# Re-timing the planned work of the dilated and sparse attention stages beside the gate-projection matmul stream, with a new PSUM bank split and plan logging

A Trainium2 kernel in Tile, reviewed for correctness before it was run.

## The reference

~~~python
import math
import jax
import jax.numpy as jnp
from jax import lax
import numpy as np
D_MODEL = 4096
BATCH = 1
SEQ = 256
DEPTH = 1
HEAD_DIM = 128
N_HEADS = D_MODEL // HEAD_DIM
N_HEADS_A = N_HEADS // 2
N_HEADS_B = N_HEADS - N_HEADS_A
D_A = N_HEADS_A * HEAD_DIM
D_B = N_HEADS_B * HEAD_DIM
D_MIX = D_A + D_B
DILATED_PATTERNS = ((128, 1), (512, 4), (2048, 16))
Q_BLOCK = 128
NSA_KV_HEADS = 2
NSA_GROUP = N_HEADS_B // NSA_KV_HEADS
D_KV_B = NSA_KV_HEADS * HEAD_DIM
CMP_BLOCK = 32
CMP_STRIDE = 16
CMP_HIDDEN = 2 * HEAD_DIM
SLC_BLOCK = 64
SLC_TOP = 16
SLC_LOCAL = 2
WIN_B = 512
NORM_EPS = 1e-6
kernel_name = 'hybrid_dilated_nsa_block'
def _in_widths():
    return (D_A, D_A, D_A, D_A, D_B, D_KV_B, D_KV_B, D_KV_B, D_KV_B, D_KV_B, D_KV_B, D_B,
            3 * N_HEADS_B)
def _split_points():
    w = _in_widths()
    return [sum(w[:i + 1]) for i in range(len(w) - 1)]
def _alibi_slopes(n):
    return jnp.exp2(-8.0 * jnp.arange(1, n + 1, dtype=jnp.float32) / n)
def _rmsnorm(x, g):
    xf = x.astype(jnp.float32)
    y = xf * lax.rsqrt(jnp.mean(xf * xf, axis=-1, keepdims=True) + NORM_EPS)
    return (y * g.astype(jnp.float32)).astype(x.dtype)
def _masked_softmax(scores, valid):
    s = jnp.where(valid, scores, -jnp.inf)
    m = jnp.max(s, axis=-1, keepdims=True)
    m = jnp.where(jnp.isfinite(m), m, 0.0)
    e = jnp.exp(s - m)
    den = jnp.sum(e, axis=-1, keepdims=True)
    den = jnp.where(den > 0, den, 1.0)
    return e / den, (m + jnp.log(den))[..., 0]
def _dilated_branch(q, k, v, window, dilation, slopes):
    B, S, H, hd = q.shape
    L = S // dilation
    W = window // dilation
    nb = -(-L // W)
    Lp = nb * W
    def sub(t, front):
        t = t.reshape(B, L, dilation, H, hd).transpose(0, 2, 1, 3, 4)
        return jnp.pad(t, ((0, 0), (0, 0), (front, Lp - L), (0, 0), (0, 0)))
    qb = sub(q, 0).reshape(B, dilation, nb, W, H, hd)
    def band(t):
        tp = sub(t, W).reshape(B, dilation, nb + 1, W, H, hd)
        return jnp.concatenate([tp[:, :, :-1], tp[:, :, 1:]], axis=3)
    kb, vb = band(k), band(v)
    scores = jnp.einsum('brnqhd,brnkhd->brnhqk', qb, kb)
    dist = W + jnp.arange(W)[:, None] - jnp.arange(2 * W)[None, :]
    key_idx = (jnp.arange(nb)[:, None] - 1) * W + jnp.arange(2 * W)[None, :]
    valid = ((dist >= 0) & (dist <= W))[None] & (key_idx >= 0)[:, None, :]
    scores = scores - slopes[:, None, None] * (dilation * dist).astype(jnp.float32)
    p, lse = _masked_softmax(scores, valid[None, None, :, None])
    o = jnp.einsum('brnhqk,brnkhd->brnqhd', p, vb)
    o = o.reshape(B, dilation, Lp, H, hd)[:, :, :L].transpose(0, 2, 1, 3, 4).reshape(B, S, H, hd)
    lse = lse.transpose(0, 1, 2, 4, 3).reshape(B, dilation, Lp, H)[:, :, :L]
    lse = lse.transpose(0, 2, 1, 3).reshape(B, S, H)
    return o, lse
def _dilated_mixture(q, k, v, slopes):
    outs, lses = [], []
    for window, dilation in DILATED_PATTERNS:
        o, l = _dilated_branch(q, k, v, window, dilation, slopes)
        outs.append(o)
        lses.append(l)
    w = jax.nn.softmax(jnp.stack(lses, axis=0), axis=0)
    return jnp.einsum('ibsh,ibshd->bshd', w, jnp.stack(outs, axis=0))
def _compress(t, pe, w1, w2):
    B, S, G, hd = t.shape
    n_c = (S - CMP_BLOCK) // CMP_STRIDE + 1
    idx = jnp.arange(n_c)[:, None] * CMP_STRIDE + jnp.arange(CMP_BLOCK)[None, :]
    blocks = t[:, idx] + pe.astype(jnp.float32)[None, None, :, None, :]
    flat = blocks.transpose(0, 1, 3, 2, 4).reshape(B, n_c, G, CMP_BLOCK * hd)
    return jax.nn.gelu(flat @ w1) @ w2
def _nsa(q, kc, vc, ks, vs, kw, vw, gates, slopes, k_pe, k_w1, k_w2, v_pe, v_w1, v_w2):
    B, S, H, hd = q.shape
    G, R = NSA_KV_HEADS, NSA_GROUP
    kcmp = _compress(kc, k_pe, k_w1, k_w2)
    vcmp = _compress(vc, v_pe, v_w1, v_w2)
    n_c = kcmp.shape[1]
    c_start = jnp.arange(n_c) * CMP_STRIDE
    c_end = c_start + CMP_BLOCK - 1
    n_s = S // SLC_BLOCK
    top = min(SLC_TOP, n_s)
    blk = jnp.arange(n_s)
    j_start = blk * SLC_BLOCK
    overlap = ((c_start[:, None] < j_start[None, :] + SLC_BLOCK)
               & (c_end[:, None] >= j_start[None, :])).astype(jnp.float32)
    ks_b = ks.reshape(B, n_s, SLC_BLOCK, G, hd).transpose(0, 3, 1, 2, 4)
    vs_b = vs.reshape(B, n_s, SLC_BLOCK, G, hd).transpose(0, 3, 1, 2, 4)
    kw_p = jnp.pad(kw, ((0, 0), (WIN_B, 0), (0, 0), (0, 0)))
    vw_p = jnp.pad(vw, ((0, 0), (WIN_B, 0), (0, 0), (0, 0)))
    qg = q.reshape(B, S, G, R, hd) * (hd ** -0.5)
    gg = gates.reshape(B, S, G, R, 3)
    sl = slopes.reshape(G, R)
    b_ix = jnp.arange(B)[:, None, None, None]
    g_ix = jnp.arange(G)[None, :, None, None]
    def one_block(n):
        t0 = n * Q_BLOCK
        t = t0 + jnp.arange(Q_BLOCK)
        qb = lax.dynamic_slice_in_dim(qg, t0, Q_BLOCK, axis=1)
        dist_c = t[:, None] - c_end[None, :]
        sc = (jnp.einsum('bqgrd,bcgd->bgrqc', qb, kcmp)
              - sl[:, :, None, None] * dist_c.astype(jnp.float32))
        p_c, _ = _masked_softmax(sc, dist_c >= 0)
        o_c = jnp.einsum('bgrqc,bcgd->bqgrd', p_c, vcmp)
        imp = jnp.einsum('bgrqc,cj->bgqj', p_c, overlap)
        cur = (t // SLC_BLOCK)[:, None]
        causal_blk = blk[None, :] <= cur
        forced = (blk[None, :] == 0) | (causal_blk & ((cur - blk[None, :]) < SLC_LOCAL))
        imp = jnp.where(forced, jnp.inf, jnp.where(causal_blk, imp, -jnp.inf))
        vals, idx = lax.top_k(imp, top)
        k_sel = ks_b[b_ix, g_ix, idx]
        v_sel = vs_b[b_ix, g_ix, idx]
        pos_s = idx[..., None] * SLC_BLOCK + jnp.arange(SLC_BLOCK)
        dist_s = (t[:, None, None] - pos_s)[:, :, None]
        valid_s = (vals > -jnp.inf)[:, :, None, :, :, None] & (dist_s >= 0)
        ss = (jnp.einsum('bqgrd,bgqjsd->bgrqjs', qb, k_sel)
              - sl[None, :, :, None, None, None] * dist_s.astype(jnp.float32))
        p_s, _ = _masked_softmax(ss.reshape(B, G, R, Q_BLOCK, top * SLC_BLOCK),
                                 valid_s.reshape(B, G, 1, Q_BLOCK, top * SLC_BLOCK))
        o_s = jnp.einsum('bgrqjs,bgqjsd->bqgrd', p_s.reshape(ss.shape), v_sel)
        kwb = lax.dynamic_slice_in_dim(kw_p, t0, Q_BLOCK + WIN_B, axis=1)
        vwb = lax.dynamic_slice_in_dim(vw_p, t0, Q_BLOCK + WIN_B, axis=1)
        pos_w = t0 - WIN_B + jnp.arange(Q_BLOCK + WIN_B)
        dist_w = t[:, None] - pos_w[None, :]
        valid_w = (dist_w >= 0) & (dist_w < WIN_B) & (pos_w[None, :] >= 0)
        sw = (jnp.einsum('bqgrd,bkgd->bgrqk', qb, kwb)
              - sl[:, :, None, None] * dist_w.astype(jnp.float32))
        p_w, _ = _masked_softmax(sw, valid_w)
        o_w = jnp.einsum('bgrqk,bkgd->bqgrd', p_w, vwb)
        gb = lax.dynamic_slice_in_dim(gg, t0, Q_BLOCK, axis=1)
        return gb[..., 0:1] * o_c + gb[..., 1:2] * o_s + gb[..., 2:3] * o_w
    out = lax.map(one_block, jnp.arange(S // Q_BLOCK))
    return out.transpose(1, 0, 2, 3, 4, 5).reshape(B, S, H * hd)
def setup_inputs(seed: int = 0) -> dict:
    key = jax.random.key(seed)
    ks = jax.random.split(key, 14)
    d_in = sum(_in_widths())
    f = CMP_BLOCK * HEAD_DIM
    nrm = jax.random.normal
    return {
        'x': nrm(ks[0], (BATCH, SEQ, D_MODEL), jnp.float32),
        'norm_g': 1.0 + 0.02 * nrm(ks[1], (DEPTH, D_MODEL), jnp.float32),
        'w_in': nrm(ks[2], (DEPTH, D_MODEL, d_in), jnp.float32) * D_MODEL ** -0.5,
        'cmp_k_pe': 0.1 * nrm(ks[3], (DEPTH, CMP_BLOCK, HEAD_DIM), jnp.float32),
        'cmp_k_w1': nrm(ks[4], (DEPTH, f, CMP_HIDDEN), jnp.float32) * f ** -0.5,
        'cmp_k_w2': nrm(ks[5], (DEPTH, CMP_HIDDEN, HEAD_DIM), jnp.float32) * CMP_HIDDEN ** -0.5,
        'cmp_v_pe': 0.1 * nrm(ks[6], (DEPTH, CMP_BLOCK, HEAD_DIM), jnp.float32),
        'cmp_v_w1': nrm(ks[7], (DEPTH, f, CMP_HIDDEN), jnp.float32) * f ** -0.5,
        'cmp_v_w2': nrm(ks[8], (DEPTH, CMP_HIDDEN, HEAD_DIM), jnp.float32) * CMP_HIDDEN ** -0.5,
        'out_g_a': 1.0 + 0.02 * nrm(ks[9], (DEPTH, D_A), jnp.float32),
        'out_g_b': 1.0 + 0.02 * nrm(ks[10], (DEPTH, D_B), jnp.float32),
        'w_out': nrm(ks[11], (DEPTH, D_MIX, D_MODEL), jnp.float32) * D_MIX ** -0.5,
        'final_g': 1.0 + 0.02 * nrm(ks[12], (D_MODEL,), jnp.float32),
    }
def reference(x, norm_g, w_in, cmp_k_pe, cmp_k_w1, cmp_k_w2, cmp_v_pe, cmp_v_w1, cmp_v_w2,
              out_g_a, out_g_b, w_out, final_g):
    B, S, _ = x.shape
    slopes_a = _alibi_slopes(N_HEADS_A)
    slopes_b = _alibi_slopes(N_HEADS_B)
    def heads(t, n):
        return t.astype(jnp.float32).reshape(B, S, n, HEAD_DIM)
    for l in range(DEPTH):
        h = _rmsnorm(x, norm_g[l])
        proj = h @ w_in[l]
        (q_a, k_a, v_a, z_a, q_b, kc, vc, ksl, vsl, kwn, vwn, z_b, g_b) = jnp.split(
            proj, _split_points(), axis=-1)
        o_a = _dilated_mixture(heads(q_a, N_HEADS_A) * (HEAD_DIM ** -0.5), heads(k_a, N_HEADS_A),
                               heads(v_a, N_HEADS_A), slopes_a).reshape(B, S, D_A)
        gates = jax.nn.sigmoid(g_b.astype(jnp.float32)).reshape(B, S, N_HEADS_B, 3)
        o_b = _nsa(heads(q_b, N_HEADS_B), heads(kc, NSA_KV_HEADS), heads(vc, NSA_KV_HEADS),
                   heads(ksl, NSA_KV_HEADS), heads(vsl, NSA_KV_HEADS),
                   heads(kwn, NSA_KV_HEADS), heads(vwn, NSA_KV_HEADS), gates, slopes_b,
                   cmp_k_pe[l], cmp_k_w1[l], cmp_k_w2[l], cmp_v_pe[l], cmp_v_w1[l], cmp_v_w2[l])
        y_a = _rmsnorm(o_a, out_g_a[l]) * jax.nn.silu(z_a.astype(jnp.float32))
        y_b = _rmsnorm(o_b, out_g_b[l]) * jax.nn.silu(z_b.astype(jnp.float32))
        y = jnp.concatenate([y_a, y_b], axis=-1).astype(x.dtype) @ w_out[l]
        x = x + y.astype(x.dtype)
    return _rmsnorm(x, final_g)
_drawn_inputs = setup_inputs
def setup_inputs(seed=0):
    import zlib
    import numpy as np
    out = dict(_drawn_inputs(seed))
    spreads = {}
    factors = {'norm_g': 3.205,
     'cmp_k_pe': 8.0,
     'out_g_a': 30.867,
     'out_g_b': 32.096,
     'final_g': 8.297,
     'cmp_v_pe': 5.465}
    for name, (base, spread) in spreads.items():
        noise = np.random.default_rng([zlib.crc32(name.encode()), seed]).standard_normal(out[name].shape)
        drawn = base * np.exp(spread * noise) if base else spread * noise
        out[name] = jnp.asarray(drawn.astype(out[name].dtype))
    for name, factor in factors.items():
        out[name] = (out[name] * factor).astype(out[name].dtype)
    return out
~~~

## The kernel before

This version passed the check below.

Parts that the change does not touch are left out, as marked.

~~~python
import heapq
import math
from collections import deque
from contextlib import ExitStack
import numpy as np
import concourse.bass as bass
import concourse.tile as tile
from concourse import mybir
from concourse._compat import with_exitstack
F32 = mybir.dt.float32
F32R = mybir.dt.float32r
BF16 = mybir.dt.bfloat16
AF = mybir.ActivationFunctionType
OP = mybir.AluOpType
AX = mybir.AxisListType
P = 128
SEQ = 256
NT = SEQ // P
DM = 4096
KT = DM // P
HD = 128
NH = 16
DH = NH * HD
CW = 512
G4 = 4
NG = KT // G4
NCHUNK = 26
OUT_AT = [(i * CW, CW) for i in range(7)] + [(7 * CW, CW // 2), (7 * CW + CW // 2, CW // 2)]
W_KW = 22 * CW
W_GATE = 27 * CW
NGATE = 48
NC = 15
CST, CBL = 16, 32
Q = 32
HID = 256
EPS = 1e-6
WARM = 13
NKP = KT // 2
FAST = [1, 0, 1, 1, 0, 1, 1, 0, 1, 1, 0, 1, 0, 1, 0, 0]
FIRST = [0, 0, 1, 0, 1, 1, 0, 1, 1, 0, 1, 1, 0, 1, 1, 0]
SCALE = HD ** -0.5
BIG = 3.0e38
SLOPES = [float(np.exp2(np.float32(-8.0 * (h + 1) / NH))) for h in range(NH)]
SPAN = P + 2 * P
CP = 16
O_W, O_W0, O_C, O_S = 0, P, 2 * P, 2 * P + CP
N_B = O_S + 2 * P
N_B0 = 2 * P + CP
N_TAB = N_B0 + N_B
N_CONST = N_TAB + NH * SPAN + P
# ... lines 51 to 65 left out
def hybrid_trunk(ctx: ExitStack, tc: tile.TileContext, a: dict):
    nc = tc.nc
    PS = bass.MemoryType.PSUM
    def opened(stack, name, bufs, **kw):
        return stack.enter_context(tc.tile_pool(name=name, bufs=bufs, reuse_waits="tile", **kw))
# ... lines 71 to 85 left out
    def rsqrt_mean(out, ss, width):
        t = room["work"].tile(list(out.shape), F32, name="rsq")
        nc.vector.tensor_scalar(t, ss, 1.0 / width, EPS, op0=OP.mult, op1=OP.add)
        nc.gpsimd.tensor_tensor(out, t, nhalf[:, : out.shape[1]], op=OP.pow)
    g_in = cst.tile([P, KT], F32, name="g_in")
    nhalf = cst.tile([P, 2], F32, name="nhalf")
    nc.vector.memset(nhalf, -0.5)
    ones = cst.tile([P, 1], F32, name="ones")
    nc.vector.memset(ones, 1.0)
    ident = cst.tile([P, P], F32, name="ident")
    g_out = cst.tile([P, KT], F32, name="g_out")
    K = {}
    QK = 8
    xh, xl = [], []
    x_raw = {}
    def load_xT(piece):
        q, half = divmod(piece, 2)
        if half == 0:
            xh.append(big.tile([P, QK, SEQ], F32R, name=f"xh{q}", tag="x", bufs=8))
            xl.append(big.tile([P, QK, SEQ], F32R, name=f"xl{q}", tag="x", bufs=8))
        t = x_raw[piece] = room["o"].tile([P, G4, SEQ], F32, name="xp", tag="o", bufs=4)
# ... lines 107 to 119 left out
    ssx = cst.tile([P, NT, 4], F32, name="ssx")
    def load_x_nat(i):
        m, q = divmod(i, 4)
        t = x_nat[i] = room["o"].tile([P, DM // 4], F32, name="xn", tag="o", bufs=4)
# ... lines 124 to 128 left out
    rstd = cst.tile([P, NT], F32, name="rstd")
    def token_rms():
        s = room["work"].tile([P, NT], F32, name="ss")
        nc.vector.reduce_sum(s, ssx, axis=AX.X)
        rsqrt_mean(rstd, s, DM)
        dg = K["dg"] = room["work"].tile([P, NT, P], F32, name="dg", tag="xg")
        for m in range(NT):
            nc.vector.tensor_scalar_mul(dg[:, m], ident, rstd[:, m : m + 1])
        K["full"] = room["work"].tile([P, P], F32, name="full", tag="st")
        nc.vector.memset(K["full"], 1.0)
    def token_rms_rows():
        pr = room["psm"].tile([P, SEQ], F32, name="pr", tag="ps")
        nc.tensor.matmul(pr, K["full"], K["dg"].rearrange("p m t -> p (m t)"), start=True, stop=True)
        rows = K["rows"] = room["work"].tile([P, 1, SEQ], F32, name="rows", bufs=1)
# ... lines 143 to 149 left out
    def sum_blocks(i):
        q, j = divmod(i, 4)
        if j == 0:
            xn[q] = room["o"].tile([P, 4, 2, SEQ], F32, name="xn", tag="o", bufs=4)
        if i % 2 == 0:
            t = x_again[i // 2] = room["work"].tile([P, G4, SEQ], F32, name="xr", tag="xr")
            nc.sync.dma_start(t, a["xT"][i // 2])
        t = x_again[i // 2]
        g = room["work"].tile([P, 2, SEQ], F32, name="xg", tag="xg")
# ... lines 159 to 162 left out
        if FAST[i]:
            a11, a21, a12 = n[:, 0, :P], n[:, 0, P:], n[:, 1, :P]
            a22 = n[:, 1, P:]
            s = room["work"].tile([P, 4, P], F32, name="st", tag="st")
            add_blocks(s, a11, a12, a21, a22)
            sops[i] = s
    def split_sums(i):
        if FAST[i]:
            s = sops[i]
            t = room["sums"].tile([P, 2, 4, P], F32R, name=f"sum{i}")
# ... lines 173 to 196 left out
    chunks = []
    def add_chunk(srcs, width, lhs, done, before=None, pace=0.5):
        chunks.append((width, lhs, done, before, pace))
        n = KT // len(srcs)
# ... lines 201 to 203 left out
    def stage_unit(u):
        src, width, k0, n, c = units[u]
        t = room["stage"].tile([P, n, width], F32, name="w", tag="w")
# ... lines 207 to 215 left out
    def split_unit(u, half):
# ... lines 217 to 219 left out
        h = room["split"].tile([P, n, width], F32R, name="wh", tag="wh")
        l = room["split"].tile([P, n, width], F32R, name="wl", tag="wl")
# ... lines 222 to 230 left out
    LOOK = 2
    def split_held(u, half, i):
        t = staged[u]
        n, width = 4, units[u][1]
        if i < 5:
            hl = room["held"].tile([P, 2, n, width], F32R, name="ehl", tag="ehl", bufs=5)
            h, l = hl[:, 0], hl[:, 1]
        else:
            h = room["split"].tile([P, n, width], F32R, name="eh", tag="wh")
            l = room["split"].tile([P, n, width], F32R, name="el", tag="wl")
# ... lines 241 to 243 left out
    def warm_up():
        idle = room["work"].tile([P, CW], BF16, name="idle", tag="st")
        nc.vector.memset(idle, 0.0)
        warm = room["psm"].tile([P, CW], F32, name="warm", tag="ps")
        for _ in range(WARM):
            nc.tensor.matmul(warm, idle[:, :P], idle, start=True, stop=True)
        first = room["work"].tile([P, 1], F32, name="first", bufs=1)
        nc.scalar.activation(first, ones, AF.Exp)
    def run_stream(begin=None, last=False):
# ... lines 253 to 258 left out
        for i, (u, s) in enumerate(subs):
# ... lines 260 to 292 left out
            if k0 == 0 and s == 0:
                if before:
                    before()
                ps = [room["acc"].tile([P, CW], F32, name="acc", tag="acc") for _ in range(NT)]
# ... lines 297 to 336 left out
    IN_PLACES, IN_BANKS = ("f0", "t", "w", "p", "f1"), ("p6", "p7", "p5", "p4", "p1", "p2", "p3", "e")
    OUT_PLACES, OUT_BANKS = ("f1", "t", "p", "f0", "w"), ("p7", "p1", "p6", "p5", "p4", "p2", "p3", "e")
    def run_pairs(w_src, dcs, lhs_of, sops, begin, places, names, out=False):
# ... lines 340 to 342 left out
        N = len(steps)
# ... lines 344 to 349 left out
        LOADS = 3
        hl = {}
        for x in places:
            if x == "t":
                sums_b = room["pairs"].tile([P, 4, CW], F32, name="bt")
            elif x == "w":
                raw = [room["pairs"].tile([P, 4, CW], F32, name=f"bw{i}") for i in range(LOADS)]
            else:
                hl[x] = room["pairs"].tile([P, 2, 4 if x == "p" else 7, CW], F32R, name="b" + x)
# ... lines 359 to 384 left out
        def put_sums(d, ps, banks):
            dst = [scratch(dcs[d][1][c])[:, m] for c, m in ((0, 0), (1, 0), (0, 1), (1, 1))]
            for b in banks:
                t = room["parts"].tile([P, CW], F32, name="parts", tag="parts", bufs=8)
# ... lines 389 to 396 left out
        def part():
            return room["parts"].tile([P, CW], F32, name="parts", tag="parts", bufs=8)
# ... lines 399 to 429 left out
        for n, (d, i) in enumerate(steps):
            if n % NKP == 0:
                ps = {b: room["banks"].tile([P, CW], F32, name=b) for b in names} if d == 0 else dict(ps)
# ... lines 433 to 453 left out
            else:
                e = n % NKP == NKP - 1
                for bank, row, cols in (("p3", 0, (B12, B22)), ("p2", 0, (B11, B21)), ("p4", 1, (B11, B21)), ("e", 1, (B12, B22))):
                    for col, b in enumerate(cols):
                        product(bank, block(i, row, col), b, e and col == 1)
                if e and d == len(dcs) - 1:
                    return lambda: keep_rest(ps) if out else put_sums(d, ps, ("p3", "p2", "p4", "e"))
                if e:
                    put_sums(d, ps, ("p3", "p2", "p4", "e"))
# ... lines 463 to 468 left out
    def scratch(key, width=CW):
        if key not in scr:
            scr[key] = dram.tile([P, NT, width], F32, name=f"scr_{key}")
        return scr[key]
    def fetch(key, width=CW):
        t = room["zq"].tile([P, NT, width], F32, name="fetched", tag="qk", bufs=2)
        nc.sync.dma_start(t, scratch(key))
        return t
    def evict_away(key, width=CW, normal=False):
        def done(ps):
            t = room["ev"].tile([P, NT, width], F32, name="away", tag="ev", bufs=3)
            for m in range(NT):
                nc.scalar.activation(t[:, m], ps[m][:, :width], AF.Copy, scale=1.0 if normal else rstd[:, m : m + 1])
            nc.sync.dma_start(scratch(key, width), t)
        return done
    o_sb = {}
    def o_tiles(which):
        if which not in o_sb:
            o_sb[which] = [room["o"].tile([P, NT, DH // 2], F32, name=f"o_{which}{q}", tag="o", bufs=4) for q in range(2)]
            o_sb["ss" + which] = cst.tile([P, NT, 4], F32, name="ss" + which)
        return o_sb[which]
    def o_at(which, c0, n):
        q, at = divmod(c0, DH // 2)
        return o_tiles(which)[q][:, :, at : at + n]
    plan = []
    clock = [0.0]
    def at(time, f, *args):
        heapq.heappush(plan, (time, len(planned), f, args))
        planned.append(time)
    planned = []
    def run_next():
        _, _, f, args = heapq.heappop(plan)
        f(*args)
    def run_plan():
        while plan and plan[0][0] <= clock[0]:
            run_next()
    tables = {}
    def load_table(head):
        if head < NH:
            tables[head] = room["work"].tile([P, SPAN], F32, name="table", bufs=2)
            nc.sync.dma_start(tables[head], a["consts"][:, N_TAB + head * SPAN : N_TAB + (head + 1) * SPAN])
    def get(key):
        st[key] = fetch(key, scr[key].shape[-1])
    turning = {}
    def turn_in(key, pair):
        pt = turning[key, pair] = room["psm"].tile([P, 2, NT, P], F32, name="pt", tag="ps")
# ... lines 515 to 518 left out
    def turned_high(key, pair, scale=None):
        if pair == 0 and key[0] == "k":
            hl = room["work"].tile([P, 2, 4, SEQ], F32R, name="kaT", tag="n", bufs=2)
            st["kT"] = hl[:, 0], hl[:, 1]
        elif pair == 0:
            st["qT"] = [room["work"].tile([P, 4, SEQ], F32R, name="qT" + x, tag="qT" + x, bufs=1) for x in "hl"]
# ... lines 525 to 528 left out
    def turned_low(key, pair, scale=None):
# ... lines 530 to 533 left out
        else:
            nc.vector.scalar_tensor_tensor(l, flat, scale, h.bitcast(F32), op0=OP.mult, op1=OP.subtract)
    def plan_turns(when, key, t, scale=None):
        for pair in range(2):
            when(t + pair, turn_in, key, pair)
            when(t + pair + 1, turned_high, key, pair, scale)
            when(t + pair + 2, turned_low, key, pair, scale)
    def values_high(key):
        v = st["v"] = room["work"].tile([P, NT, 4, 2, HD], F32R, name="va", tag="n", bufs=2)
        for m in range(NT):
            nc.scalar.activation(v[:, m, :, 0], st[key][:, m].rearrange("p (j d) -> p j d", j=4), AF.Copy)
    def values_low(key):
        v = st["v"]
        for m in range(NT):
            nc.vector.tensor_sub(v[:, m, :, 1], st[key][:, m].rearrange("p (j d) -> p j d", j=4),
                                 v[:, m, :, 0].bitcast(F32))
    def plan_a(hg, when, following):
        q, k, v = f"q{hg}", f"k{hg}", f"v{hg}"
        plan_turns(when, q, 0, SCALE)
        if hg == 0:
            when(0, values_high, v)
            when(1, values_low, v)
            when(2, get, k)
            when(3, get, following[0])
            plan_turns(when, k, 8)
            when(10.5, get, following[1])
            t0 = 11
        else:
            when(2, get, v)
            plan_turns(when, k, 2)
            when(4, get, following[0])
            when(8, values_high, v)
            when(9, values_low, v)
            when(9.5, get, following[1])
            t0 = 5
        parts = [slice(0, P), slice(P, SPAN)]
        live = {}
        def scores(j):
            qh, ql = st["qT"]
            kh, kl = st["kT"]
            s = live["s", j] = room["psm"].tile([P, SPAN], F32, name="s", tag="ps")
            mm3(s[:, :P], qh[:, j, :P], ql[:, j, :P], kh[:, j, :P], kl[:, j, :P])
            mm3(s[:, P:], qh[:, j, P:], ql[:, j, P:], kh[:, j], kl[:, j])
        def maxima(j):
            n = live["n", j] = room["zq"].tile([P, SPAN], F32, name="n", tag="zt", bufs=4)
            nc.vector.tensor_sub(n, tables.pop(hg * 4 + j), live.pop(("s", j)))
            mn = live["mn", j] = room["work"].tile([P, NT], F32, name="mn", tag="mn", bufs=4)
            for m in range(NT):
                nc.vector.tensor_reduce(mn[:, m : m + 1], n[:, parts[m]], axis=AX.X, op=OP.min)
            load_table(hg * 4 + j + 2)
        def weights(j):
            n, mn = live["n", j], live.pop(("mn", j))
            den = live["den", j] = room["work"].tile([P, NT], F32, name="den", tag="den", bufs=4)
# ... lines 587 to 589 left out
        def turn(j):
            n = live.pop(("n", j))
            pt = live["pt", j] = room["psm"].tile([P, SPAN], F32, name="pt", tag="ps")
# ... lines 593 to 595 left out
        def high(j):
            h = live["h", j] = room["work"].tile([P, CW], F32R, name="pah", tag="pTh", bufs=2)
            nc.scalar.activation(h[:, :SPAN], live["pt", j], AF.Copy)
        def low(j):
            l = live["l", j] = room["work"].tile([P, CW], F32R, name="pal", tag="pTl", bufs=2)
            nc.vector.tensor_sub(l[:, :SPAN], live.pop(("pt", j)), live["h", j][:, :SPAN].bitcast(F32))
        def values(j):
            ph, pl = live.pop(("h", j)), live.pop(("l", j))
            po = live["po", j] = room["pso"].tile([P, NT, 2, HD], F32, name="po", tag="po")
            for m, blocks in enumerate([[(0, 0)], [(P, 0), (2 * P, 1)]]):
                out = po[:, m].rearrange("p s d -> p (s d)")
                for c, b in blocks:
                    vb = st["v"][:, b, j].rearrange("p s d -> p (s d)")
                    nc.tensor.matmul(out, ph[:, c : c + P], vb, start=b == 0, stop=False)
                    nc.tensor.matmul(out, pl[:, c : c + P], vb, start=False, stop=b == m)
        def first_half(j):
            nc.scalar.activation(o_at("a", (hg * 4 + j) * HD, HD), live["po", j][:, :, 0], AF.Copy)
        def both_halves(j):
            oh = o_at("a", (hg * 4 + j) * HD, HD)
            nc.vector.tensor_add(oh, oh, live.pop(("po", j))[:, :, 1])
        def divide(j):
            oh, rden = o_at("a", (hg * 4 + j) * HD, HD), live.pop(("den", j))
            for m in range(NT):
                nc.scalar.activation(oh[:, m], oh[:, m], AF.Copy, scale=rden[:, m : m + 1])
        for j in range(4):
            for d, f in enumerate((scores, maxima, weights, turn, high, low, values, first_half, both_halves, divide)):
                when(t0 + 4 * j + d, f, j)
        when(t0 + 22, square_sums, "a", hg, 0)
        when(t0 + 23, square_sums, "a", hg, 1)
        return t0 + 13
    def square_sums(which, hg, m):
        junk = room["zq"].tile([P, CW], F32, name="junk", tag="zt", bufs=4)
        nc.scalar.activation(junk, o_at(which, hg * CW, CW)[:, m], AF.Square,
                             accum_out=o_sb["ss" + which][:, m, hg : hg + 1])
    def rms_of(which):
        s = room["work"].tile([P, NT], F32, name="so")
        nc.vector.reduce_sum(s, o_sb["ss" + which], axis=AX.X)
        r = cst.tile([P, NT], F32, name="ro" + which)
# ... lines 634 to 638 left out
    def get_gates(which, *ids):
        t = room["o"].tile([P, 2, NT, CW], F32, name="sz2", tag="o", bufs=4) if which == "a" else None
        for n, i in enumerate(ids):
            if t is None:
                z = fetch(f"z{which}{i}")
# ... lines 644 to 656 left out
    def plan_gates(when, which, t, *ids):
        for n in range(0, len(ids), 2):
            when(t, get_gates, which, *ids[n : n + 2])
        for n, i in enumerate(ids):
            when(t + 6, silu, which, i)
            when(t + 7 + n, gate, which, i)
# ... lines 663 to 665 left out
    def gate_z(which, i):
        def done(ps):
            sz = [room["zq"].tile([P, CW], F32, name="sz", tag="zt", bufs=4) for m in range(NT)]
# ... lines 669 to 673 left out
            else:
                for m in range(NT):
                    nc.sync.dma_start(scratch(f"z{which}{i}")[:, m], sz[m])
        return done
    def plan_turned(which, f0, t):
        q, j0 = divmod(f0 + (NH if which == "b" else 0), QK)
# ... lines 680 to 682 left out
        def turn():
            if yh[q] is None:
                yh[q] = big.tile([P, QK, SEQ], F32R, name=f"yh{q}", tag="x", bufs=8)
                yl[q] = big.tile([P, QK, SEQ], F32R, name=f"yl{q}", tag="x", bufs=8)
            pt = live["pt"] = room["psm"].tile([P, 2, NT, P], F32, name="pt", tag="ps")
# ... lines 688 to 693 left out
        def parts():
            h, l = [x[q][:, j0 : j0 + 2].rearrange("p j (m t) -> p j m t", m=NT) for x in (yh, yl)]
            return h, l, o_at(which, f0 * P, 2 * P).rearrange("p m (j t) -> p j m t", j=2)
        def high():
            h, l, src = parts()
            nc.scalar.activation(h, src, AF.Copy)
        def low():
            h, l, src = parts()
            nc.vector.tensor_sub(l, src, h.bitcast(F32))
            turned.update((k, k + 1))
        for d, f in enumerate((turn, back, high, low)):
            at(t + d, f)
    y_sops = {}
    def plan_sum_y(which, f0, t):
# ... lines 708 to 711 left out
        def add():
            n = o_at(which, f0 * P, 2 * P)
            s = live["s"] = room["res0"].tile([P, 4, P], F32, name="st", tag="st", bufs=2)
            add_blocks(s, n[:, 0, :P], n[:, 0, P:], n[:, 1, :P], n[:, 1, P:])
        def high():
            y_sops[i] = room["sums"].tile([P, 2, 4, P], F32R, name=f"ysum{i}")
            nc.scalar.activation(y_sops[i][:, 0], live["s"], AF.Copy)
        def low():
            nc.vector.tensor_sub(y_sops[i][:, 1], live["s"], y_sops[i][:, 0].bitcast(F32))
        for d, f in enumerate((add, high, low)):
            at(t + d, f)
        return t + 1.5
    B = {}
    def open_b():
        B["gates"] = room["work"].tile([P, NT, NGATE], F32, name="gates", bufs=1)
        B["kch"] = room["work"].tile([P, 2, CP], F32R, name="kch", bufs=1)
        B["kcl"] = room["work"].tile([P, 2, CP], F32R, name="kcl", bufs=1)
        B["vc3"] = room["work"].tile([3 * Q, 2, HD], F32R, name="vc3", bufs=1)
    def plan_compress(when):
        live = {}
        def zt(shape, name, dtype=F32):
            return room["zq"].tile(shape, dtype, name=name, tag="zt", bufs=4)
        def load_small(c):
            live["pe", c] = room["work"].tile([P, CBL], F32, name="pe", tag="pe", bufs=1)
            nc.sync.dma_start(live["pe", c], a[f"cmp_{'kv'[c]}_pe"])
        def load_w2(c):
            live["w2", c] = zt([P, 2, HD], "w2")
            nc.sync.dma_start(live["w2", c], a[f"cmp_{'kv'[c]}_w2"])
        def load_w1(i):
            if i < 8:
                live["w1", i] = room["o"].tile([P, 2 * 4, HID], F32, name="w1", tag="o", bufs=4)
                nc.sync.dma_start(live["w1", i], a[f"cmp_{'kv'[i // 4]}_w1"][i % 4])
        def turn(c):
            pt = live["pt", c] = room["psm"].tile([P, 2, NT, P], F32, name="pt", tag="ps")
# ... lines 746 to 752 left out
        def blocks(c):
            bt = live["bt", c] = room["work"].tile([P, CBL, 2, NC], F32, name="bt", tag="qTh", bufs=1)
# ... lines 755 to 759 left out
        def blocks_high(c):
            live["b", c] = room["o"].tile([P, CBL, 2, 2, NC], F32R, name="bhl", tag="o", bufs=4)
            nc.scalar.activation(live["b", c][:, :, 0], live["bt", c], AF.Copy)
        def blocks_low(c):
            b = live["b", c]
            nc.vector.tensor_sub(b[:, :, 1], live.pop(("bt", c)), b[:, :, 0].bitcast(F32))
        def first_high(i):
            w = live["w", i] = room["work"].tile([P, 2, 4, HID], F32R, name="w1hl", tag="n", bufs=2)
            hs = slice(4 * (i % 2), 4 * (i % 2) + 4)
            nc.scalar.activation(w[:, 0], live["w1", i // 2][:, hs], AF.Copy)
        def first_low(i):
            w = live["w", i]
            hs = slice(4 * (i % 2), 4 * (i % 2) + 4)
# ... lines 773 to 776 left out
        def first(i):
            c, grp = divmod(i, 8)
            if grp == 0:
                live["ph"] = room["pso"].tile([4 * NC, HID], F32, name="ph", tag="po")
            w = live.pop(("w", i))
            for j in range(4):
# ... lines 783 to 785 left out
                nc.tensor.matmul(live["ph"], both, w[:, 1, j], start=False, stop=l == CBL - 1)
        def halves():
            live["halves"] = zt([4 * NC, HID], "halves")
            nc.scalar.activation(live["halves"], live.pop("ph"), AF.Copy)
        def turn_halves():
            pt = live["pt"] = room["psm"].tile([P, 2, 2, 2 * NC], F32, name="pt", tag="ps")
# ... lines 792 to 795 left out
        def gelu_in():
            u = live["u"] = room["work"].tile([P, 2, 2 * NC], F32, name="gu", tag="gu", bufs=1)
            nc.scalar.activation(u, live["pt"][:, :, 0], AF.Copy)
        def gelu_inner():
            u = live["u"]
            x = live["x"] = room["work"].tile([P, 2, 2 * NC], F32, name="gx", tag="gx", bufs=1)
# ... lines 802 to 804 left out
            nc.vector.tensor_mul(u, u, x)
        def gelu_tanh():
            nc.scalar.activation(live["u"], live["u"], AF.Tanh, scale=math.sqrt(2.0 / math.pi))
        def gelu_out():
            u, x = live["u"], live["x"]
            nc.vector.tensor_scalar(u, u, 1.0, 0.5, op0=OP.add, op1=OP.mult)
            nc.vector.tensor_mul(x, x, u)
        def hidden_high():
            h = live["hh"] = room["work"].tile([P, 2, 2, 2 * NC], F32R, name="hhl", tag="hhl", bufs=1)
            nc.scalar.activation(h[:, 0], live["x"], AF.Copy)
        def hidden_low():
            h = live["hh"]
            nc.vector.tensor_sub(h[:, 1], live["x"], h[:, 0].bitcast(F32))
        def second_high(c):
            w = live["w2s", c] = zt([P, 2, 2, HD], "w2hl", F32R)
            nc.scalar.activation(w[:, 0], live["w2", c], AF.Copy)
        def second_low(c):
            w = live["w2s", c]
            nc.vector.tensor_sub(w[:, 1], live.pop(("w2", c)), w[:, 0].bitcast(F32))
        def second_keys():
            pk = live["pk"] = room["psm"].tile([P, 2, NC], F32, name="pk", tag="ps")
            w, h = live.pop(("w2s", 0)), live["hh"]
            for hf in range(2):
                mm3(pk.rearrange("p g c -> p (g c)"), w[:, 0, hf], w[:, 1, hf], h[:, 0, hf], h[:, 1, hf],
                    start=hf == 0, stop=hf == 1)
        def keys():
            nc.vector.tensor_copy(B["kc"][:, :, :NC], live.pop("pk"))
        def wide(g):
# ... lines 833 to 842 left out
        def second_values(g):
            pv = live["pv", g] = room["psm"].tile([3 * Q, HD], F32, name="pv", tag="ps")
            w, r = live["w2s", 1], live.pop(("r", g))
            for hf in range(2):
                mm3(pv, r[:, 0, hf], r[:, 1, hf], w[:, 0, hf], w[:, 1, hf], start=hf == 0, stop=hf == 1)
        def values(g):
            pv = live.pop(("pv", g))
            nc.scalar.activation(B["vc3"][:, g], pv, AF.Copy)
            nc.vector.tensor_sub(B["vc3"][Q : 2 * Q, g], pv[Q : 2 * Q], B["vc3"][Q : 2 * Q, g].bitcast(F32))
        gelu = (halves, turn_halves, gelu_in, gelu_inner, gelu_tanh, gelu_out)
        when(-6, load_w1, 0)
        when(-4, load_w1, 1)
        when(-5, load_small, 0)
        for c in range(2):
            when(c, turn, c)
            when(c + 1, keep, c)
        when(2.5, get, "k2")
        for c, t in ((0, 3), (1, 20)):
            for d, f in enumerate((blocks, blocks_high, blocks_low)):
                when(t + d + (c if d else 0), f, c)
            when(t + 13, load_w2, c)
            when(t + 19, second_high, c)
            when(t + 20, second_low, c)
        when(4, load_small, 1)
        for i in range(16):
            t = 5 + 2 * i + 2 * (i // 8)
            for d, f in enumerate((first_high, first_low, first)):
                when(t + d, f, i)
        for c, t in ((0, 22), (1, 40)):
            for d, f in enumerate(gelu):
                when(t + d, f)
        when(28, hidden_high)
        when(29, hidden_low)
        when(30, second_keys)
        when(31, keys)
        for g in range(2):
            for d, f in enumerate((wide, wide_high, wide_low, second_values, values)):
                when(46 + 2 * g + d, f, g)
        return 37
    def plan_start_b(when):
        live = {}
        def turn_keys(br, key):
            pt = live["pt", br] = room["psm"].tile([P, 2, NT, P], F32, name="pt", tag="ps")
# ... lines 886 to 888 left out
        def keys_high(br):
            if "kBh" not in st:
                for x in "hl":
                    st["kB" + x] = room["kv"].tile([P, 2, N_B], F32R, name="kB" + x)
# ... lines 893 to 903 left out
        def values_high(br):
            if "vBh" not in st:
                v = room["kv"].tile([P, 2, NT, 2, 2 * HD], F32R, name="vB")
                st["vBh"], st["vBl"] = v[:, 0], v[:, 1]
            nc.scalar.activation(st["vBh"][:, :, br], source(br), AF.Copy)
        def values_low(br):
            nc.vector.tensor_sub(st["vBl"][:, :, br], source(br), st["vBh"][:, :, br].bitcast(F32))
        def gates_exp():
# ... lines 912 to 916 left out
        when(1, keys_high, 1)
        when(1.5, get, "vg")
        when(2, keys_low, 1)
        when(5, turn_keys, 0, "sel")
        when(6, keys_high, 0)
        when(7, keys_low, 0)
        when(7, values_high, 0)
        when(8, values_low, 0)
        when(8.5, get, "qb0")
# ... lines 926 to 929 left out
    def plan_b(hg, m, when):
# ... lines 931 to 940 left out
        def scores(j, i):
            a0, a1 = cuts[i]
            qh, ql = st["qT"]
            s = live["s", j, i] = room["psm"].tile([P, a1 - a0], F32, name="s", tag="ps")
            mm3(s, qh[:, j, ms], ql[:, j, ms], st["kBh"][:, g, a0:a1], st["kBl"][:, g, a0:a1])
        def distances(j, i):
            a0, a1 = cuts[i]
            if j == i == 0:
                live["n"] = room["work"].tile([P, 4, 2 * O_S], F32, name="nb", tag="n", bufs=2)
            nc.vector.scalar_tensor_tensor(live["n"][:, j, a0:a1], K["DB"][m][:, a0 - lo : a1 - lo], SLOPES[hg * 4 + j],
                                           live.pop(("s", j, i)), op0=OP.mult, op1=OP.subtract)
        def maxima(j):
            mn = live["mn", j] = room["work"].tile([P, 2], F32, name="mn", tag="mn", bufs=4)
            nc.vector.tensor_reduce(mn, branches(j), axis=AX.X, op=OP.min)
        def weights(j):
            n, mn = live["n"], live.pop(("mn", j))
            if j == 0:
                live["den"] = room["work"].tile([P, 4, 2], F32, name="den", tag="denb", bufs=2)
# ... lines 959 to 970 left out
        def compressed_maxima():
            c = live["n"][:, :, O_C:O_S]
            mc = room["work"].tile([P, 4], F32, name="mc", tag="mc", bufs=2)
# ... lines 974 to 978 left out
        def weigh_compressed():
            c = live["n"][:, :, O_C:O_S]
            dc = room["work"].tile([P, 4], F32, name="dc", tag="dc", bufs=2)
# ... lines 982 to 992 left out
        vs = slice(g * HD, (g + 1) * HD)
        blocks = [(O_W0 - b * P, P, b, 1) for b in range(m + 1)] + [(O_S + b * P, P, b, 0) for b in range(m + 1)]
        blocks += [(O_C, 3 * Q, None, None)]
        def turn(i):
            where, rows, b, _ = blocks[i]
            pt = live["pt", i] = room["psm"].tile([P, 4, P], F32, name="pt", tag="ps")
            for j in range(4):
# ... lines 1000 to 1004 left out
        def flat(i):
            return live["pt", i][: blocks[i][1]].rearrange("p j t -> p (j t)")
        def high(i):
            h = live["h", i] = room["work"].tile([P, CW], F32R, name="pbh", tag="pTh", bufs=2)
            nc.scalar.activation(h[: blocks[i][1]], flat(i), AF.Copy)
        def low(i):
            if blocks[i][2] is not None:
                l = live["l", i] = room["work"].tile([P, CW], F32R, name="pbl", tag="pTl", bufs=2)
                nc.vector.tensor_sub(l, flat(i), live["h", i].bitcast(F32))
            live.pop(("pt", i))
        def values(i):
            if i == 0:
                live["o"] = room["pso"].tile([P, CW], F32, name="po", tag="po")
            _, rows, b, br = blocks[i]
            h = live.pop(("h", i))
            if b is None:
                nc.tensor.matmul(live["o"], B["vc3"][:, g], h[:rows], start=False, stop=i == len(blocks) - 1)
            else:
                mm3(live["o"], st["vBh"][:, b, br, vs], st["vBl"][:, b, br, vs], h, live.pop(("l", i)), start=i == 0, stop=False)
        def out_turned():
            live["oT"] = room["zq"].tile([P, 4, P], F32, name="oT", tag="zt", bufs=4)
            nc.scalar.activation(live["oT"].rearrange("p j t -> p (j t)"), live.pop("o"), AF.Copy)
        def turn_out():
            pt = live["pt"] = room["psm"].tile([P, 4, P], F32, name="pt", tag="ps")
# ... lines 1029 to 1031 left out
        def out():
            nc.scalar.activation(o_at("b", hg * CW, CW)[:, m], live.pop("pt").rearrange("p j t -> p (j t)"), AF.Copy)
        if m == 0:
            plan_turns(when, f"qb{hg}", -3, SCALE)
            if hg < 3:
                when(-1.5, get, f"qb{hg + 1}")
        for j in range(4):
            for i in range(len(cuts)):
                when(2 * j + i, scores, j, i)
                when(2 * j + i + 1, distances, j, i)
            when(2 * j + len(cuts), maxima, j)
            when(2 * j + len(cuts) + 1, weights, j)
        t = 8 + len(cuts)
        when(t - 0.5, compressed_maxima)
        when(t + 0.5, compressed_weights)
# ... lines 1047 to 1051 left out
        when(t + 4, compressed_low)
        step = 2 if m else 3
        t += 1.5
        for i in range(len(blocks)):
            for d, f in enumerate((turn, high, low, values)):
                when(t + step * i + d, f, i)
        t += step * (len(blocks) - 1) + 4
        when(t, out_turned)
        when(t + 1, turn_out)
        when(t + 2, out)
        when(t + 3, square_sums, "b", hg, m)
        return t + 4
# ... lines 1064 to 1069 left out
    NOUT = 9
    ssr = cst.tile([P, NT, NOUT], F32, name="ssr")
    def load_x(pool, i):
        c0, width = OUT_AT[i]
        xr = room[pool].tile([P, NT, width], F32, name="xr", tag="xr", bufs=1 if i == 0 else 2)
        nc.gpsimd.dma_start(xr, a["x"][:, c0 : c0 + width].rearrange("(m p) c -> p m c", p=P))
        return xr
    def load_gf(pool, width):
        gf = room[pool].tile([P, width], F32, name="gf", bufs=1)
# ... lines 1079 to 1081 left out
    def square_r(pool, r, m, i):
        junk = room[pool].tile([P, r.shape[-1]], F32, name="junk", tag="junk", bufs=1 if i == 0 else 2)
        nc.scalar.activation(junk, r, AF.Square, accum_out=ssr[:, m, i : i + 1])
    def res_at(i, m):
        c0, width = OUT_AT[i]
        q, at = divmod(c0, DM // 2)
        if (q, m) not in res:
            res[q, m] = room["o"].tile([P, DM // 2], F32, name=f"r{q}{m}", tag="o", bufs=4)
# ... lines 1090 to 1113 left out
    def out_chunk(i):
        def before():
            res["in", i] = load_x("zq", i)
        def done(ps, only=None):
            xr, gf = res["in", i], gf_at(i)
            for m in range(NT) if only is None else [only]:
# ... lines 1120 to 1127 left out
    def finish(m, gf):
        s = room["work"].tile([P, 1], F32, name="sr")
        nc.vector.reduce_sum(s, ssr[:, m], axis=AX.X)
        r = cst.tile([P, 1], F32, name=f"rout{m}")
# ... lines 1132 to 1152 left out
    def next_stage():
# ... lines 1154 to 1157 left out
        splitted.clear()
    def banks(acc, psm, pso):
        stack = ExitStack()
        for name, n in (("acc", acc), ("psm", psm), ("pso", pso)):
# ... lines 1162 to 1170 left out
    room["apart"].tile([P, 3 * HID], F32, name="apart")
# ... lines 1172 to 1180 left out
    hooks[1, 17] = token_rms
    hooks[1, 20] = lambda: (token_rms_rows(), evict_away("kvc")(first_ps), tasks.append(sums()))
    for i in range(NKP):
        hooks[3, 2 * i + 1] = lambda i=i: renew_x(i)
    run_stream()
    while tasks:
# ... lines 1187 to 1189 left out
    def begin_pairs():
        evict_away("vg", 2 * HD + NGATE, normal=True)(last_ps)
        psum.close()
        room["banks"] = opened(psum, "banks", 1, space=PS)
        right.close()
        room["parts"] = opened(right, "parts", 1, side="right")
    dcs = []
    for i in (0, 2):
        for n, c in (("q", 0), ("k", 4), ("v", 8)):
            dcs.append(((c + i, c + i + 1), (f"{n}{i}", f"{n}{i + 1}")))
        dcs.append(((16 + i, 17 + i), (f"qb{i}", f"qb{i + 1}")))
    ordered = ExitStack()
    ordered.enter_context(tc.manual_schedule())
    rest = run_pairs(a["w_in"], dcs, x_lhs, sops, begin_pairs, IN_PLACES, IN_BANKS)
    inner.close()
    sbuf.close()
    next_stage()
    room["first"] = False
    mid, top = ExitStack(), ExitStack()
    for name, n in (("stage", 3), ("split", 3), ("o", 4)):
# ... lines 1210 to 1212 left out
    def open_b():
        B["gates"] = room["work"].tile([P, NT, NGATE], F32, name="gates", bufs=1)
        B["kc"] = room["work"].tile([P, 2, CP], F32, name="kc", bufs=1)
        B["vc3"] = room["work"].tile([3 * Q, 2, HD], F32R, name="vc3", bufs=1)
        B["c3"] = room["work"].tile([P, 4, 3, Q], F32R, name="c3", bufs=1)
    def begin_rest():
        rest()
        psum.close()
        right.close()
        psum.enter_context(banks(4, 3, 1))
        room["kv"] = opened(right, "kv", 1, side="right")
        open_b()
        get("v0")
        get("q0")
        load_table(0)
        load_table(1)
        cmat = room["work"].tile([P, N_TAB], F32, name="cmat", bufs=1)
# ... lines 1230 to 1234 left out
    def plan_attentions():
        clock[0] = 0.0
        now = 4.0
        def stage(rate):
            def when(step, f, *args):
                at(start + step * rate, f, *args)
            start = now
            return when
        following = [("q1", "k1"), ("kvc", "q2"), ("q3", "k3"), ("kw", "sel")]
        for hg in range(4):
            if hg == 2:
                now += RATE_C * plan_compress(stage(RATE_C))
            when = stage(RATE_A)
            steps = plan_a(hg, when, following[hg])
            if hg == 3:
                plan_start_b(lambda step, f, *args: when(step + 11, f, *args))
                when(38, mixer_done, "a")
                plan_gates(when, "a", 38, 0, 1, 2, 3)
                steps = 29
            now += RATE_A * steps
        for hg in range(4):
            for m in range(NT):
                when = stage(RATE_B)
                steps = plan_b(hg, m, when)
                if (hg, m) == (3, 1):
                    when(steps, mixer_done, "b")
                    plan_gates(when, "b", steps + 0.5, 0, 1)
                now += RATE_B * (11 if m else 10)
    RATE_A, RATE_C, RATE_B = 0.75, 0.6, 1.0
    z_chunks = [("a", 12, i) for i in range(1, 4)] + [("b", 22, i) for i in range(4)]
    for which, c, i in z_chunks:
        add_chunk(w_chunk(c + i), CW, x_lhs, gate_z(which, i), pace=0)
    n_in = len(chunks)
    def turn_ys(which, f0):
        for n in range(4):
            plan_turned(which, f0 + 2 * n, clock[0] + 1.5 * n)
    hooks[n_in - 1, 0] = lambda: plan_gates(lambda t, *f: at(clock[0] + t, *f), "b", 10, 2)
    hooks[n_in - 1, 8] = lambda: turn_ys("a", 0)
    hooks[n_in - 1, 16] = lambda: turn_ys("a", 8)
    hooks[n_in - 1, 24] = lambda: turn_ys("b", 0)
    def last_turns():
        turn_ys("b", 8)
        t = clock[0] + 8
        for which in "ab":
            for f in range(0, 16, 2):
# ... lines 1280 to 1283 left out
    def before_out():
        while len(gated) < 8:
            run_next()
        top.close()
# ... lines 1288 to 1295 left out
    run_stream(begin_rest)
    while plan:
        run_next()
    mid.close()
    room["pairs"] = opened(inner, "pairs", 1)
    def begin_out():
        first_chunk(first_out, *room["in0"])
        psum.close()
        room["banks"] = opened(psum, "banks", 1, space=PS)
        right2.close()
        room["parts"] = opened(right2, "parts", 1, side="right")
# ... lines 1307 to 1335 left out
def kernel(x, norm_g, w_in, cmp_k_pe, cmp_k_w1, cmp_k_w2, cmp_v_pe, cmp_v_w1, cmp_v_w2,
# ... lines 1337 to 1362 left out
    for name, arr in arrays.items():
        arr = np.ascontiguousarray(arr)
        feeds[f"in_{name}"] = arr
        aps[name] = nc.dram_tensor(f"in_{name}", arr.shape, mybir.dt.from_np(arr.dtype), kind="ExternalInput").ap()
    aps["out"] = nc.dram_tensor("out", (SEQ, DM), F32, kind="ExternalOutput").ap()
# ... lines 1368 to 1372 left out
~~~

## The change

The attention work is issued from a time-ordered heap while the projection matmuls stream. The change spaces dependent steps further apart, such as turn, high, low and values, so that the tensor engine waits less on evictions. It moves one PSUM bank from the accumulator pool to the small-matmul pool (3, 4, 1). It stretches the compression plan, brings the next query group's transposes forward, sets `RATE_B` to 0.95 so that everything still fits beside the stream, and prints each plan event for inspection.

~~~diff
--- before.py
+++ after.py
@@ -496,9 +496,10 @@
         heapq.heappush(plan, (time, len(planned), f, args))
         planned.append(time)
     planned = []
     def run_next():
-        _, _, f, args = heapq.heappop(plan)
+        _t, _, f, args = heapq.heappop(plan)
+        print('PLAN', round(_t,2), round(clock[0],2), f.__name__, *[x for x in args if isinstance(x,(int,str))])
         f(*args)
     def run_plan():
         while plan and plan[0][0] <= clock[0]:
             run_next()
@@ -556,17 +557,17 @@
             when(2, get, k)
             when(3, get, following[0])
             plan_turns(when, k, 8)
             when(10.5, get, following[1])
-            t0 = 11
+            t0 = 13
         else:
             when(2, get, v)
             plan_turns(when, k, 2)
             when(4, get, following[0])
-            when(8, values_high, v)
-            when(9, values_low, v)
-            when(9.5, get, following[1])
-            t0 = 5
+            when(12, values_high, v)
+            when(13, values_low, v)
+            when(13.5, get, following[1])
+            t0 = 7
         parts = [slice(0, P), slice(P, SPAN)]
         live = {}
         def scores(j):
             qh, ql = st["qT"]
@@ -616,14 +617,16 @@
         def divide(j):
             oh, rden = o_at("a", (hg * 4 + j) * HD, HD), live.pop(("den", j))
             for m in range(NT):
                 nc.scalar.activation(oh[:, m], oh[:, m], AF.Copy, scale=rden[:, m : m + 1])
+        steps = ((0, scores), (1, maxima), (2, weights), (5, turn), (6, high), (7, low), (10, values),
+                 (11, first_half), (12, both_halves), (13, divide))
         for j in range(4):
-            for d, f in enumerate((scores, maxima, weights, turn, high, low, values, first_half, both_halves, divide)):
+            for d, f in steps:
                 when(t0 + 4 * j + d, f, j)
-        when(t0 + 22, square_sums, "a", hg, 0)
-        when(t0 + 23, square_sums, "a", hg, 1)
-        return t0 + 13
+        when(t0 + 26, square_sums, "a", hg, 0)
+        when(t0 + 27, square_sums, "a", hg, 1)
+        return t0 + 11
     def square_sums(which, hg, m):
         junk = room["zq"].tile([P, CW], F32, name="junk", tag="zt", bufs=4)
         nc.scalar.activation(junk, o_at(which, hg * CW, CW)[:, m], AF.Square,
                              accum_out=o_sb["ss" + which][:, m, hg : hg + 1])
@@ -664,8 +667,9 @@
         rms_of(which)
         finished.add(which)
     def gate_z(which, i):
         def done(ps):
+            print('PLAN done', clock[0], which, i)
             sz = [room["zq"].tile([P, CW], F32, name="sz", tag="zt", bufs=4) for m in range(NT)]
             for m in range(NT):
                 nc.scalar.activation(sz[m], ps[m], AF.Silu if which in finished else AF.Copy)
             if which in finished:
@@ -848,38 +852,38 @@
         def values(g):
             pv = live.pop(("pv", g))
             nc.scalar.activation(B["vc3"][:, g], pv, AF.Copy)
             nc.vector.tensor_sub(B["vc3"][Q : 2 * Q, g], pv[Q : 2 * Q], B["vc3"][Q : 2 * Q, g].bitcast(F32))
-        gelu = (halves, turn_halves, gelu_in, gelu_inner, gelu_tanh, gelu_out)
         when(-6, load_w1, 0)
         when(-4, load_w1, 1)
         when(-5, load_small, 0)
         for c in range(2):
             when(c, turn, c)
             when(c + 1, keep, c)
         when(2.5, get, "k2")
-        for c, t in ((0, 3), (1, 20)):
-            for d, f in enumerate((blocks, blocks_high, blocks_low)):
-                when(t + d + (c if d else 0), f, c)
-            when(t + 13, load_w2, c)
-            when(t + 19, second_high, c)
-            when(t + 20, second_low, c)
-        when(4, load_small, 1)
+        for c, times in ((0, (3, 4, 5)), (1, (26, 28.5, 29.5))):
+            for t, f in zip(times, (blocks, blocks_high, blocks_low)):
+                when(t, f, c)
+        when(6, load_small, 1)
         for i in range(16):
-            t = 5 + 2 * i + 2 * (i // 8)
-            for d, f in enumerate((first_high, first_low, first)):
+            t = 7 + 2.5 * i + 2 * (i // 8)
+            for d, f in ((0, first_high), (1, first_low), (3.5, first)):
                 when(t + d, f, i)
-        for c, t in ((0, 22), (1, 40)):
-            for d, f in enumerate(gelu):
+        gelu = ((0, halves), (2, turn_halves), (3, gelu_in), (4, gelu_inner), (5, gelu_tanh), (6, gelu_out))
+        for c, t in ((0, 29), (1, 51)):
+            when(t - 9, load_w2, c)
+            when(t, second_high, c)
+            when(t + 1, second_low, c)
+            for d, f in gelu:
                 when(t + d, f)
-        when(28, hidden_high)
-        when(29, hidden_low)
-        when(30, second_keys)
-        when(31, keys)
+        when(36, hidden_high)
+        when(37, hidden_low)
+        when(39, second_keys)
+        when(40, keys)
         for g in range(2):
             for d, f in enumerate((wide, wide_high, wide_low, second_values, values)):
-                when(46 + 2 * g + d, f, g)
-        return 37
+                when(58 + 2 * g + d, f, g)
+        return 52
     def plan_start_b(when):
         live = {}
         def turn_keys(br, key):
             pt = live["pt", br] = room["psm"].tile([P, 2, NT, P], F32, name="pt", tag="ps")
@@ -1031,11 +1035,11 @@
                 nc.tensor.transpose(pt[:, j], oT[:, j], ident)
         def out():
             nc.scalar.activation(o_at("b", hg * CW, CW)[:, m], live.pop("pt").rearrange("p j t -> p (j t)"), AF.Copy)
         if m == 0:
-            plan_turns(when, f"qb{hg}", -3, SCALE)
+            plan_turns(when, f"qb{hg}", -5, SCALE)
             if hg < 3:
-                when(-1.5, get, f"qb{hg + 1}")
+                when(-3.5, get, f"qb{hg + 1}")
         for j in range(4):
             for i in range(len(cuts)):
                 when(2 * j + i, scores, j, i)
                 when(2 * j + i + 1, distances, j, i)
@@ -1050,18 +1054,18 @@
         when(t + 2, weigh_compressed)
         when(t + 3, compressed_high)
         when(t + 4, compressed_low)
         step = 2 if m else 3
-        t += 1.5
+        t += 2.5
         for i in range(len(blocks)):
-            for d, f in enumerate((turn, high, low, values)):
+            for d, f in ((0, turn), (1, high), (2, low), (3.9, values)):
                 when(t + step * i + d, f, i)
-        t += step * (len(blocks) - 1) + 4
+        t += step * (len(blocks) - 1) + 5
         when(t, out_turned)
-        when(t + 1, turn_out)
-        when(t + 2, out)
-        when(t + 3, square_sums, "b", hg, m)
-        return t + 4
+        when(t + 2.5, turn_out)
+        when(t + 3.5, out)
+        when(t + 4.5, square_sums, "b", hg, m)
+        return t + 5.5
     def y_lhs(k, m):
         while k not in turned:
             run_next()
         q, j = divmod(k, QK)
@@ -1218,9 +1222,9 @@
     def begin_rest():
         rest()
         psum.close()
         right.close()
-        psum.enter_context(banks(4, 3, 1))
+        psum.enter_context(banks(3, 4, 1))
         room["kv"] = opened(right, "kv", 1, side="right")
         open_b()
         get("v0")
         get("q0")
@@ -1246,12 +1250,14 @@
                 now += RATE_C * plan_compress(stage(RATE_C))
             when = stage(RATE_A)
             steps = plan_a(hg, when, following[hg])
             if hg == 3:
-                plan_start_b(lambda step, f, *args: when(step + 11, f, *args))
+                plan_start_b(lambda step, f, *args: when(step + 15, f, *args))
                 when(38, mixer_done, "a")
                 plan_gates(when, "a", 38, 0, 1, 2, 3)
-                steps = 29
+                steps = 34
+            elif hg == 1:
+                steps = 24
             now += RATE_A * steps
         for hg in range(4):
             for m in range(NT):
                 when = stage(RATE_B)
@@ -1259,9 +1265,9 @@
                 if (hg, m) == (3, 1):
                     when(steps, mixer_done, "b")
                     plan_gates(when, "b", steps + 0.5, 0, 1)
                 now += RATE_B * (11 if m else 10)
-    RATE_A, RATE_C, RATE_B = 0.75, 0.6, 1.0
+    RATE_A, RATE_C, RATE_B = 0.75, 0.6, 0.95
     z_chunks = [("a", 12, i) for i in range(1, 4)] + [("b", 22, i) for i in range(4)]
     for which, c, i in z_chunks:
         add_chunk(w_chunk(c + i), CW, x_lhs, gate_z(which, i), pace=0)
     n_in = len(chunks)
~~~

## The check

The check is the build for the chip, then a run in the instruction-level simulator with its race detector on. The run must end, and the outputs must be finite and agree with the reference within bounds. The ways it can end:

A. it passes
B. a data race: two accesses to the same memory (SBUF, PSUM or DRAM) that nothing orders, a PSUM bank conflict among them
C. a semaphore race: a wait that different increments can meet, or an increment or clear that is not ordered with a wait and can change what the wait sees
D. deadlock or hang: instructions wait on each other for ever, whether the build finds the cycle, the simulator stops, or the run times out
E. NaN or inf turns up in an output or on the way
F. wrong values: finite, but they differ from the reference by more than the check allows
G. a read of memory that was never written or still holds another tile's data, or an access out of bounds
H. the build refuses the kernel: no space, an operand or instruction that the hardware rules do not allow, or a check of the builder such as low-precision accumulation
I. the chip stops the program with an error

## The review, before the run

The kernel runs under `manual_schedule`, so heap order is program order. Closures read shared Python state such as `st["qT"]` when they are popped. The main risk is therefore the order of pops.

**PSUM.** `banks(3, 4, 1)` still uses 8 banks. A chunk takes two `acc` tiles, so the next chunk's second tile reuses the first one evicted. That is safe if `done` is emitted at the end of the chunk, as its use suggests. `pso` has one slot: `ph` starts at 46.3, after hg 1's last `both_halves` at 45.25. In part B, `out_turned` precedes the next `values(0)` (22.5 against 26.4 steps, then 25.5 against 26.4).

**Tag "n", two slots.** `va` for hg 1 comes at step 12, absolute 31.0, after hg 0's last `values` at 30.25. `w1hl` starts at 44.2, after 43.75. `first` at +3.5 with spacing 2.5 keeps two live. `nb` never exceeds two.

**Tag "o", four slots.** `blocks_high(1)` at 28.5 follows `first(7)` at 28. `o_a`'s second tile is first written after compression has finished. Safe.

**Tag "qk".** Each `get` follows the last read of the tile it replaces. Safe.

**qT in the A stages, one slot.** The next group's `turned_high` lands exactly on `scores(3)`: 25 against 24+1, and 19 against 18+1. Steps of 0.75 add exactly at these magnitudes, so the times tie. `len(planned)` then puts `scores` first. Safe.

**qT in the B stages: least trusted.** `plan_turns(when, f"qb{hg}", -5, SCALE)` puts `turned_high(qb, 0)` at step -4. The previous (hg-1, m=1) block lasts 11 steps, so this falls on its step 7. The 528 columns at m=1 exceed a 512-column bank, so there are two cuts, and `scores(3, 1)` is also at 2·3+1 = 7. Before the change the turn was at -2, two steps later.

The intended tie now depends on multiples of 0.95, which are not exact in binary:

- B starts at 110.2. Block (0,1) starts at 119.7, (1,0) at 130.15, (1,1) at 139.65 and (2,0) at 150.1.
- For hg 0→1, both expressions round to the same double near 126.35. Insertion order saves this one.
- For hg 1→2, `scores(3,1)` is at 139.65 + 7·0.95, which rounds to 146.3. `turned_high("qb2", 0)` is at 150.1 - 3.8, which rounds to 146.29999999999998. It is one ulp earlier and is popped first.
- For hg 2→3, the same rounding gives the same inversion near 166.25.

`turned_high` with `pair == 0` rebinds `st["qT"]` to two new tiles. It fills only the first pair of heads of the high tile. Next, `scores(3, 1)` executes `qh, ql = st["qT"]` and multiplies `qh[:, 3, ms]` and `ql[:, 3, ms]`. Head 3 of the new high tile has no writer yet, and its slot still holds qb1's bytes. The new low tile has not been written at all. Dependency tracking cannot repair this, because the wrong tile object is named. The simulator refuses such a read. The builder might instead stop on a tile read before its first write.

**Tail.** `mixer_done("b")` falls just under 209. If the clock is 192 at the last chunk's first step, `gate(b,2)` is at 209, so the order holds by an ulp. `gate(b,0)` is at 216.125, while `turn_ys("b", 0)` is planned from 216 on the same clock. Without a guard in the hidden lines, the first pair would be transposed ungated, giving wrong values. This is a second doubt, but it comes later in the run.

**Numerics and synchronisation.** The arithmetic, masks and dtypes are unchanged. Tile generates the semaphores, so a data or semaphore race is unlikely. The prints are harmless.

Chances: A 10%, B 2%, C 1%, D 8%, E 4%, F 9%, G 56%, H 9%, I 1%.

Forecast: G

## The result

The version read memory that it had not written, or went out of bounds.

~~~text
RuntimeError: Attempt to read data for sbuf tensor qTh_8806 (id: 805) accessed memory that's potentially conflicting with
  - qTh_8375 (line 525, id: 739)
~~~

## Why

The fault is one scheduling margin in `plan_b`. The line `plan_turns(when, f"qb{hg}", -5, SCALE)` puts `turned_high` for pair 0 at step -4 of a query group's first block. The block before it is the previous group's m = 1 block, 11 steps long (`now += RATE_B * (11 if m else 10)`). So `turned_high` lands on that block's step 7.

At m = 1 the scores cover 528 columns, more than a 512-column bank. With two cuts, `when(2 * j + i, scores, j, i)` puts `scores(3, 1)` on step 7 too. The old offset of -3 left two steps between them; the new one leaves none.

The heap orders by time first and by insertion only on an exact tie. The two times come from different starts:

- Groups 0 to 1: both round to the same double near 126.35. `scores` was planned first and is popped first.
- Groups 1 to 2: `scores(3, 1)` is 139.65 + 7·0.95, which gives 146.3. `turned_high("qb2", 0)` is 150.1 - 3.8, which gives 146.29999999999998, so it is popped first.
- Groups 2 to 3: the same inversion, 166.24999999999997 against 166.25.

Popped first, `turned_high` rebinds `st["qT"]` to two new tiles and fills the first two heads of the high one. Then `qh, ql = st["qT"]` in `scores(3, 1)` takes the new tiles and reads head 3, which has no writer yet. The tag has `bufs=1`, so those bytes still belong to the earlier tile.

That is the message: `qTh_8806` is read while its memory conflicts with `qTh_8375 (line 525, id: 739)`. The change adds one line above this point, so line 525 of the new file is the allocation `st["qT"] = [room["work"].tile(...`.

No repair is shown. A small one that the arithmetic supports, not run, is to pass -4.5 in place of -5. `turned_high` then falls on step 7.5 of the previous block, about 0.475 time units after `scores(3, 1)`, far above rounding. The last low half falls on step -1.5, still before `scores(0, 0)`. `turn_in` for pair 1 then ties exactly with the `get` at -3.5. It is planned first, and the `get` takes the other of the two "qk" slots.

With two cuts, this puts `turned_high` after `scores(3, 1)` by a margin that rounding cannot undo. Restoring `RATE_B` to 1.0 alone would not, by arithmetic and not run. With the new start of 110.2, groups 0 to 1 compare 131.2 - 4, which is 127.19999999999999, with 120.2 + 7, which is 127.2.

The prints, `banks(3, 4, 1)` and the re-timing of the dilated and compression stages play no part in this message, except that the stage lengths set the start of 110.2.

Not settled: the message names no group, so the 1-to-2 boundary rests on the arithmetic. The lines that build `cuts` are left out; with three cuts the overlap would occur at the first boundary without any rounding. The operand order inside `mm3` is left out, and so is how the unwritten low tile would have been treated. Whether the gating order near the end of the plan holds was not shown.

## On a chip

Probably no harm at this place, though nothing shown ran on a chip. By the code, and if the unwritten low tile is read at its one slot, head 3 of the one-slot tiles still holds the previous group's own query bytes, which are the bytes `scores(3, 1)` needs, and the pair-1 write that replaces them would be ordered after the read. The right result would rest on the slot's leftover contents alone, so the checker objects to a real ordering error.

## The review in hindsight

The review was right in letter and cause. The deciding step was to refuse to treat equal decimal times as equal keys: "It is one ulp earlier and is popped first". It carried the starts 110.2, 119.7, 130.15, 139.65 and 150.1 through double rounding and compared each pair. It then followed the rebinding: "It fills only the first pair of heads of the high tile".

It separated the safe ties from the unsafe ones correctly. In the dilated stages the 0.75 steps add exactly, so insertion order decides. The first boundary of the sparse stage also ties.

One real limit: it ties the danger to multiples of 0.95 ("The intended tie now depends on multiples of 0.95, which are not exact in binary"). The zero margin from -5 does not need that rate to fail: a rate of 1.0 from the same start also inverts one boundary by arithmetic. A reader could wrongly conclude that restoring the rate repairs the kernel.

The doubt about the tail of the plan was neither confirmed nor refuted by this run.

## What to carry to other kernels

When a change moves events in a plan sorted by floating-point time, list every producer that rebinds a shared handle against the last consumer of the old one, and require a visible gap. Two times that are equal on paper but built from different starts can differ by one ulp, and insertion order helps only on an exact tie. Give this check first to tags with `bufs=1` that are reached through a mutable dictionary entry, where a late consumer silently picks up the next, partly written tile.
